# A change to a kernel

A Trainium2 kernel in Tile. Each change is traced through the code before it is run; then its result is given, and at the end why.

## The inputs

From the reference program:

~~~python
D_MODEL = 1024
BATCH = 1
SEQ = 256
DEPTH = 2
N_EVEN = (DEPTH + 1) // 2
N_ODD = DEPTH // 2
EPS = 1e-6
LRU_WIDTH = D_MODEL // 2
LRU_BLOCKS = 8
LRU_BLOCK = LRU_WIDTH // LRU_BLOCKS
CONV_W = 4
LRU_C = 8.0
FOX_HEADS = 8
FOX_HEAD_DIM = (D_MODEL // 2) // FOX_HEADS
FOX_WIDTH = FOX_HEADS * FOX_HEAD_DIM
Q_BLOCK = 128
EVEN_SPLITS = [LRU_WIDTH, 2 * LRU_WIDTH, 2 * LRU_WIDTH + FOX_WIDTH, 2 * LRU_WIDTH + 2 * FOX_WIDTH, 2 * LRU_WIDTH + 3 * FOX_WIDTH]
EVEN_IN = 2 * LRU_WIDTH + 3 * FOX_WIDTH + FOX_HEADS
GLA_HEADS = 4
GLA_DK = (D_MODEL // 2) // GLA_HEADS
GLA_DV = D_MODEL // GLA_HEADS
GLA_RANK = 16
GLA_TAU = 16.0
GLA_CHUNK = 64
GLA_KW = GLA_HEADS * GLA_DK
GLA_VW = GLA_HEADS * GLA_DV
ODD_SPLITS = [GLA_KW, 2 * GLA_KW, 2 * GLA_KW + GLA_VW, 2 * GLA_KW + 2 * GLA_VW]
ODD_IN = 2 * GLA_KW + 2 * GLA_VW + GLA_RANK
D_FF = 2816
N_EXPERTS = 8
TOP_K = 2
D_FF_EXPERT = 3584
kernel_name = "hybrid_rglru_fox_gla_moe"
~~~

The reference program's inputs, by name, type and shape:

~~~text
x: float32 [1, 256, 1024]
norm_mix: float32 [2, 1024]
norm_ffn: float32 [2, 1024]
norm_final: float32 [1024]
ev_w_in: float32 [1, 1024, 2568]
ev_conv_w: float32 [1, 4, 512]
ev_conv_b: float32 [1, 512]
ev_ga_w: float32 [1, 8, 64, 64]
ev_ga_b: float32 [1, 512]
ev_gx_w: float32 [1, 8, 64, 64]
ev_gx_b: float32 [1, 512]
ev_lambda: float32 [1, 512]
ev_f_b: float32 [1, 8]
ev_w_out: float32 [1, 1024, 1024]
ev_ffn_w1: float32 [1, 1024, 2816]
ev_ffn_w3: float32 [1, 1024, 2816]
ev_ffn_w2: float32 [1, 2816, 1024]
od_w_in: float32 [1, 1024, 3088]
od_gate_w2: float32 [1, 16, 512]
od_gate_b: float32 [1, 512]
od_head_norm: float32 [1, 1024]
od_w_out: float32 [1, 1024, 1024]
od_router: float32 [1, 1024, 8]
od_exp_w1: float32 [1, 8, 1024, 3584]
od_exp_w3: float32 [1, 8, 1024, 3584]
od_exp_w2: float32 [1, 8, 3584, 1024]
~~~

## The kernel

This version passes the check below. Parts that the changes do not touch are left out, as marked.

~~~python
from contextlib import ExitStack, contextmanager
import concourse.bass as bass
import concourse.tile as tile
from concourse import mybir
F32 = mybir.dt.float32
F32R = mybir.dt.float32r
BF16 = mybir.dt.bfloat16
U32 = mybir.dt.uint32
I32 = mybir.dt.int32
AF = mybir.ActivationFunctionType
ALU = mybir.AluOpType
AX = mybir.AxisListType
P = 128
T = 256
NB = T // P
D = 1024
KD = D // P
EPS = 1e-6
# ... lines 19 to 37 left out
def build(tc, a, out, dump=None, stop=None):
    nc = tc.nc
    ctx = ExitStack()
    with ctx:
        _build(ctx, tc, nc, a, out, dump or (lambda *_: None), stop)
def _build(ctx, tc, nc, a, out, dump, stop):
    V, S, G, PE, SP = nc.vector, nc.scalar, nc.gpsimd, nc.tensor, nc.sync
    PSUM = bass.MemoryType.PSUM
    def pool(name, bufs=1, side="left", **kw):
        return tc.tile_pool(name=name, bufs=bufs, side=side, reuse_waits="tile", **kw)
    const = ctx.enter_context(pool("const"))
    sm = ctx.enter_context(pool("sm", 4))
    psT = ctx.enter_context(pool("psT", 2, space=PSUM))
# ... lines 51 to 54 left out
    slot = [1, 4]
# ... lines 56 to 68 left out
    def pt_(name):
        return psT.tile([P, 512], F32, tag="t", name=name)
# ... lines 71 to 74 left out
    def load(src, name, cuts=1, between=None):
# ... lines 76 to 80 left out
        n = src.shape[-1] // cuts
        for i in range(cuts):
            d = SP.dma_start(t[:, i * n:(i + 1) * n], src[:, i * n:(i + 1) * n])
# ... lines 84 to 88 left out
    def loose(ins):
        return ins
    def half_steps(raw, name, n=2, cuts=1):
        r, steps = [], []
        for i in range(n):
# ... lines 94 to 99 left out
            for c in range(cuts):
                c = slice(c * m, c * m + m)
                steps.append((h[:, c], l[:, c], part[:, c]))
            r.append((h, l))
        return r, steps
    def halves(raw, name, n=2, cuts=1, each=loose):
        r, steps = half_steps(raw, name, n, cuts)
        for step in steps:
            split(*step, each)
        return r
    def split(dh, dl, src, each=loose, copy=S.copy):
        h = each(copy(dh, src))
        each(V.tensor_sub(dl, src, dh.bitcast(F32)))
        return h
    def mm3(ps, st, mv, first, last, each=None):
        for i, (x, y) in enumerate(((0, 0), (0, 1), (1, 0))):
            m = PE.matmul(ps, st[x], mv[y], start=first and i == 0, stop=last and i == 2)
            if each:
                each(m)
    S.preload_act_table_set("natural_log_exp_and_others")
    res = const.tile([P, NB, D], F32, name="res")
    cm = const.tile([P, CM_N], F32, name="cm")
    pc = const.tile([P, PC_N], F32, name="pc")
    gnp = ctx.enter_context(pool("gnp"))
    def gain(i, q=S):
        g = gnp.tile([P, D], F32, tag="gn", name=f"gn{i}")
        q.dma_start(g, a["gn"][i:i + 1, :].to_broadcast([P, D]))
        return g
    g0 = gnp.tile([1, D], F32, tag="gn", name="gn0")
    SP.dma_start(g0, a["gn"][0:1, :])
    SP.dma_start(res[:, 0, :], a["x"][0:P, :])
    SP.dma_start(cm, a["cm"])
    wv = load(a["evin"][0], "wv", 4, between=lambda i: i == 1 and SP.dma_start(res[:, 1, :], a["x"][P:T, :]))
    SP.dma_start(pc, a["pc"])
    ident = cm[:, CM_ID:CM_ID + P]
    onesb = const.tile([P, P], BF16, name="onesb")
    tw = const.tile([P, 2, 64], F32, tag="tw", name="tw")
    triub = tw[:, 0].bitcast(BF16)
    wr = tw[:, 1].rearrange("p (k e) -> p k e", k=KD)
    mh = const.tile([P, 1], F32, name="mh")
    V.memset(mh, -0.5)
    def rstd_of(ss, n, name, scale, r=None, each=loose):
        v = sm.tile([P, n], F32, tag="rv", name=f"{name}v")
        each(V.tensor_scalar(v, ss, scale, EPS, op0=ALU.mult, op1=ALU.add))
        if r is None:
            r = sm.tile([P, n], F32, tag="rs", name=f"{name}r")
        G.tensor_tensor(r, v, mh[:, 0:1].to_broadcast([P, n]), op=ALU.pow)
        return r
    nrm = ctx.enter_context(pool("nrm"))
    def norm_stat(x, name, each=loose):
        xn = nrm.tile([P, D], F32, tag="xn", name=f"{name}n")
        ss = sm.tile([P, 1], F32, tag="ss", name=f"{name}s")
        each(S.activation(xn, x, AF.Square, accum_out=ss))
        return xn, rstd_of(ss, 1, name, 1.0 / D, None, each)
    def norm_half(xn, x, r, g, half, each=loose):
        c = slice(half * 512, half * 512 + 512)
        each(V.scalar_tensor_tensor(xn[:, c], x[:, c], r, g[half], op0=ALU.mult, op1=ALU.mult))
    def norm(x, g, name):
        xn, r = norm_stat(x, name)
        V.scalar_tensor_tensor(xn, x, r, g, op0=ALU.mult, op1=ALU.mult)
        return xn
    def to_T(xn, dst, b, name, js=range(KD // 4), each=loose):
        for j in js:
            ps = pt_(f"{name}t{j}")
            for q in range(4):
                k = 4 * j + q
                each(PE.transpose(ps[:, q * P:(q + 1) * P], xn[:, k * P:(k + 1) * P], ident))
            v = ps.rearrange("p (q t) -> p q t", q=4)
            split(dst[0][:, 4 * j:4 * j + 4, b * P:(b + 1) * P], dst[1][:, 4 * j:4 * j + 4, b * P:(b + 1) * P], v, each)
# ... lines 169 to 194 left out
    def proj_K(w, yT, k0, name):
        for b in range(NB):
            c = slice(b * P, (b + 1) * P)
            for half in range(2):
                ps = pj(f"{name}{b}{half}")
                for k in range(4):
                    H, L = (t.rearrange("p (k c) -> p k c", c=D)[:, k % 2, half * 512:half * 512 + 512] for t in w[k // 2])
                    mm3(ps, (yT[0][:, k0 + k, c], yT[1][:, k0 + k, c]), (H, L), k == 0, k == 3)
                resid(b, half, ps)
    def resid(b, half, ps):
        c = slice(half * 512, half * 512 + 512)
        return V.tensor_add(res[:, b, c], res[:, b, c], ps)
    def log1p_exp_neg_abs(o, z, e, u, each=loose):
        each(S.activation(e, z, AF.Abs))
        each(S.activation(e, e, AF.Exp, scale=-1.0))
        V.tensor_scalar(u, e, 1.0, None, op0=ALU.add)
        V.scalar_tensor_tensor(e, u, 1.0, e, op0=ALU.subtract, op1=ALU.subtract)
        each(S.activation(o, u, AF.Ln))
        each(S.activation(u, o, AF.Exp, scale=-1.0))
# ... lines 214 to 217 left out
    with banks(a=2, b=2, c=2):
        with pool("st") as st:
# ... lines 220 to 223 left out
            def warm(n, name):
                ps = pt_(name)
                for _ in range(n):
                    tc.keep_in_program_order(PE.matmul(ps, idle[:, :P], idle, start=True, stop=True))
            warm(WARM[0], "warm0")
            gains = [pa(f"pg{half}") for half in range(2)]
            for half in range(2):
                tc.keep_in_program_order(
                    PE.matmul(gains[half], ones, g0[:, half * 512:half * 512 + 512], start=True, stop=True))
            warm(WARM[1], "warm1")
        pin = tc.keep_in_program_order
        w, steps = half_steps(wv, "wv", cuts=2)
        for b in range(NB):
            x = res[:, b, :]
            xn, r = norm_stat(x, f"n0{b}", pin)
            if b:
                split(*steps[2], pin)
            for half in range(2):
                norm_half(xn, x, r, gains, half, pin)
            if not b:
                split(*steps[0], pin)
            to_T(xn, xT, b, f"n0{b}", each=pin)
            split(*steps[1 + 2 * b], pin)
        dump("xTh", xT[0]); dump("xTl", xT[1])
        with pool("ev") as ev:
            wf = ev.tile([P, KD, 16], F32, name="wf")
            SP.dma_start(wf, a["evf"])
            caus = ev.tile([P, P], F32, name="caus")
            SP.dma_start(caus, a["masks"][0])
            def t4(name, tag=None, dt=F32):
                return ev.tile([P, 4, T], dt, tag=tag or name, name=name)
            NR = 80
            wfs = tuple(ev.tile([P, KD, 5, 16], F32R, tag="pT", name=f"wf{i}", bufs=2) for i in range(2))
            wfb = wf.unsqueeze(2).to_broadcast([P, KD, 5, 16])
            pin(V.tensor_copy(wfs[0], wfb))
            pin(V.tensor_tensor(wfs[1], wfb, wfs[0].bitcast(F32), op=ALU.subtract))
            wxr = halves(load(a["evin"][1], "wxr"), "wxr", each=pin)
# ... lines 261 to 263 left out
            V.tensor_scalar(sp[:, 1, :], lam, -1.0, 0.0, op0=ALU.mult, op1=ALU.max)
            V.tensor_add(sp[:, 2, :], sp[:, 0, :], sp[:, 1, :])
            V.tensor_scalar(sp[:, 3, :], sp[:, 2, :], 4.0, None, op0=ALU.mult)
# ... lines 267 to 274 left out
            V.tensor_scalar(fz, psf[:NR, :T], pc[:NR, PC_FB:PC_FB + 1], None, op0=ALU.add)
            log1p_exp_neg_abs(fl, fz, cs, ft)
            V.scalar_tensor_tensor(fl, fz, 0.0, fl, op0=ALU.min, op1=ALU.subtract)
            V.memset(ft, 1.0)
            V.tensor_tensor_scan(cs, ft, fl, 0.0, op0=ALU.mult, op1=ALU.add)
            dump("cs", cs)
            part = ev.tile([NR, T], BF16, name="part")
            V.tensor_copy(part, cs)
            for q in (3, 4):
                V.scalar_tensor_tensor(cs, part, pc[:NR, PC_FM + q:PC_FM + q + 1], cs, op0=ALU.mult, op1=ALU.add)
# ... lines 285 to 287 left out
            V.tensor_scalar(ci, part, pc[:NR, PC_FM:PC_FM + 1], pc[:NR, PC_FM + 1:PC_FM + 2], op0=ALU.mult, op1=ALU.add)
            V.tensor_scalar(cj, part, pc[:NR, PC_FM + 2:PC_FM + 3], pc[:NR, PC_FM:PC_FM + 1], op0=ALU.mult, op1=ALU.add)
            rb = ev.tile([NR, H8, T], BF16, name="rb")
            for h in range(H8):
                V.tensor_scalar(rb[:, h, :], cj, cm[:NR, CM_DEL + h:CM_DEL + h + 1], None, op0=ALU.mult)
            gw = ev.tile([P, 2, 4, P], F32, tag="gw", name="gw")
            v = ev.tile([P, NB, 512], F32, name="v")
            proj_M([w], xT, lambda b, i, ps: S.copy(v[:, b, :], ps), "pv")
            identb = ev.tile([P, P], BF16, name="identb")
            tc.keep_in_program_order(V.tensor_copy(identb, ident))
# ... lines 298 to 301 left out
            SP.dma_start(gw, a["gaw"])
            proj_S(wxr, xT, lambda hf, ps: S.copy(xr[:, 2 * hf:2 * hf + 2, 3:], ps), "pxr")
            def conv():
                xc = t4("xc")
                for t in range(4):
                    wj = lambda j: pc[:, PC_CONVW + 4 * t + j:PC_CONVW + 4 * t + j + 1]
                    V.tensor_scalar(xc[:, t, :], xr[:, t, 0:T], wj(0), pc[:, PC_CONVB + t:PC_CONVB + t + 1],
                                    op0=ALU.mult, op1=ALU.add)
                    for j in range(1, 4):
                        V.scalar_tensor_tensor(xc[:, t, :], xr[:, t, j:j + T], wj(j), xc[:, t, :],
                                               op0=ALU.mult, op1=ALU.add)
                dump("xc", xc)
# ... lines 314 to 320 left out
            def put_y(hf, ps):
                pin(S.activation(yr[:, 2 * hf:2 * hf + 2, :], ps, AF.Gelu_apprx_tanh))
                if not hf:
                    split(*k_steps[0], pin)
            proj_S(wyr, xT, put_y, "pyr")
            rg, ig, qv = t4("rg"), t4("ig"), t4("qv")
            for t in range(4):
                ps = (pb, pt_)[t // 2](f"gg{t}")
                for q in range(2):
                    pin(PE.matmul(ps[:, q * T:(q + 1) * T], gw[:, q, t, :], xc[:, t, :], start=True, stop=True))
                pin(S.activation(rg[:, t, :], ps[:, :T], AF.Sigmoid, bias=pc[:, PC_GAB + t:PC_GAB + t + 1]))
                pin(S.activation(ig[:, t, :], ps[:, T:], AF.Sigmoid, bias=pc[:, PC_GXB + t:PC_GXB + t + 1]))
            for t in range(4):
                pin(S.activation(rg[:, t, :], rg[:, t, :], AF.Tanh, scale=sp4[:, t:t + 1]))
            split(*k_steps[1], pin, V.tensor_copy)
            st = ev.tile([P, 4, 3 + T], F32, tag="xr", name="st")[:, :, :T]
            sq = pin(S.activation(st, rg, AF.Sqrt))
# ... lines 338 to 341 left out
            G.memset(qz[64:P, :, 0, :], 0.0)
            G.memset(qz[0:64, :, 1, :], 0.0)
            kT = t4("kT")
            def put_q(hf, ps):
                if not hf:
                    pin(S.activation(xc, rg, AF.Ln, bias=1.0))
                    pin(S.activation(xc, xc, AF.Exp, scale=-1.0))
                    for step in o_steps[:2]:
                        split(*step, pin, V.tensor_copy)
# ... lines 351 to 354 left out
            pin(V.scalar_tensor_tensor(qv, rg, 1.0, xc, op0=ALU.add, op1=ALU.mult))
            pin(V.scalar_tensor_tensor(qv, qv, 2.0, xc, op0=ALU.subtract, op1=ALU.mult))
            pin(V.tensor_mul(ig, ig, qv))
            pin(V.scalar_tensor_tensor(ig, st, -2.0, ig, op0=ALU.mult, op1=ALU.mult))
            pin(V.scalar_tensor_tensor(rg, rg, 1.0, qv, op0=ALU.subtract, op1=ALU.mult))
            hl = qv
            for t in range(4):
                pin(V.tensor_tensor_scan(hl[:, t, :], rg[:, t, :], ig[:, t, :], 0.0, op0=ALU.mult, op1=ALU.add))
            dump("hl", hl)
            ya = (t4("yah", "xc", F32R), t4("yal", "gw", F32R))
            yb = (t4("ybh", "rg", F32R), t4("ybl", "ig", F32R))
            def scores(b, hp):
                n = P * (b + 1)
                pl = pa(f"pl{b}{hp}")
                for s in range(2):
                    o = pl[:, s * n:(s + 1) * n]
                    pin(PE.matmul(o, qz[:, hp, s, b * P:(b + 1) * P], kT[:, hp, 0:n], start=True, stop=False))
                    pin(PE.matmul(o, ci[:, b * P:(b + 1) * P], rb[:, 2 * hp + s, 0:n], start=False, stop=False))
                    pin(PE.matmul(o[:, n - P:n], identb, causb, start=False, stop=True))
                mx = sm.tile([P, 2], F32, tag="mx", name=f"mx{b}{hp}")
                sme = sm.tile([P, 2], F32, tag="sme", name=f"sme{b}{hp}")
# ... lines 376 to 378 left out
            def exps(pl, mx, p, sme, n):
                for s in range(2):
                    pin(S.activation(p[:, s * n:(s + 1) * n], pl[:, s * n:(s + 1) * n], AF.Exp, bias=mx[:, s:s + 1],
                                     accum_out=sme[:, s:s + 1]))
                return p, sme, n
            def weights(p, sme, n):
                pin(V.reciprocal(sme, sme))
                for s in range(2):
                    pin(V.tensor_scalar(p[:, s * n:(s + 1) * n], p[:, s * n:(s + 1) * n], sme[:, s:s + 1], None, op0=ALU.mult))
                return p
            def turned(b, hp, p):
                n = 2 * P * (b + 1)
                pt = pt_(f"pt{b}{hp}")
                for i in range(2 * (b + 1)):
                    pin(PE.transpose(pt[:, i * P:(i + 1) * P], p[:, i * P:(i + 1) * P], ident))
                pT = ev.tile([P, 512], F32, tag="pT", name=f"pT{b}{hp}", bufs=2)
                pin(S.copy(pT[:, :n], pt[:, :n]))
                return pT
            def values(b, hp, pT):
                n = P * (b + 1)
                pv = pb(f"pv{b}{hp}")
                for s in range(2):
                    vc = slice((2 * hp + s) * 64, (2 * hp + s) * 64 + 64)
                    for j in range(b + 1):
                        pin(PE.matmul(pv[64 * s:64 * s + 64, 0:P], v[:, j, vc], pT[:, s * n + j * P:s * n + j * P + P],
# ... lines 404 to 406 left out
            def out_part(w, yT, b, half, ps, ks):
                c = slice(b * P, (b + 1) * P)
                for k in ks:
                    H, L = (t.rearrange("p (k c) -> p k c", c=D)[:, k % 2, half * 512:half * 512 + 512] for t in w[k // 2])
# ... lines 411 to 413 left out
            wo1, steps = half_steps(load(a["evout"][1], "wo1"), "wo1", cuts=2)
            gains1 = gain(1)
            f130, more = half_steps(load(a["ffn13"][0], "f130"), "f130", cuts=2)
            steps += more
            def early():
                for hf in range(2):
                    c = slice(2 * hf, 2 * hf + 2)
                    pin(V.tensor_mul(yr[:, c, :], yr[:, c, :], hl[:, c, :]))
                    pin(S.copy(ya[0][:, c, :], yr[:, c, :]))
                    ahead.append(exps(*scores(*todo[hf])))
# ... lines 424 to 431 left out
            def high(step):
                pin(S.copy(step[0], step[2]))
            for step in o_steps[2:]:
                high(step)
            proj_S(wk, xT, lambda hf, ps: pin(S.copy(kT[:, 2 * hf:2 * hf + 2, :], ps)), "pk", early)
            dump("qz", qz); dump("kT", kT); dump("v", v)
            high(steps[0])
            low(steps[0])
            high(steps[1])
            fT = pairT(act, "fT", "xT")
            for i, (b, hp) in enumerate(todo):
# ... lines 443 to 451 left out
                if i == 6:
                    xn, r = norm_stat(res[:, 0, :], "n10", pin)
# ... lines 454 to 462 left out
                if i == 6:
                    pin(V.scalar_tensor_tensor(xn, res[:, 0, :], r, gains1, op0=ALU.mult, op1=ALU.mult))
                if i < 7:
                    low(steps[i + 1])
                if i < 6:
                    ahead.append(weights(*p))
                    high(steps[i + 2])
# ... lines 470 to 473 left out
            dump("yTh", ya[0]); dump("h1", res)
    def done():
        for b in range(NB):
            SP.dma_start(out[b * P:(b + 1) * P, :], res[:, b, :])
    if stop == 1:
        return done()
    with banks(a=2, b=4):
        gains = gains1
        xT = fT
        with pool("fn", 2) as fn:
            acc = {(b, half): pb(f"fy{b}{half}") for b in range(NB) for half in range(2)}
            def down(s, hid, w2, b, halfs=range(2), each=None):
                H, L = (t.rearrange("p (k c) -> p k c", c=D) for t in w2)
                for half in halfs:
                    for k in range(2):
                        c, o = slice(b * P, b * P + P), slice(half * 512, half * 512 + 512)
                        mm3(acc[b, half], (hid[0][:, k, c], hid[1][:, k, c]), (H[:, k, o], L[:, k, o]),
                            s == 0 and k == 0, s == NSUB - 1 and k == 1, each)
            def up_tok(s, w, hid, b, mid=None):
# ... lines 493 to 504 left out
                def rest():
                    pt = pt_(f"pw{s}{b}")
                    for k in range(2):
                        pin(PE.transpose(pt[:, k * P:(k + 1) * P], hs[:, k * P:(k + 1) * P], ident))
                    split(hid[0][:, :, c], hid[1][:, :, c], pt[:, :T].rearrange("p (k t) -> p k t", k=2), pin)
                return rest
            def new_hid(s):
                return tuple(fn.tile([P, 2, T], F32R, tag=f"h{i}", name=f"hid{i}{s}", bufs=3) for i in range(2))
            ws, hids, w2s = {}, {}, {}
            def get_w(s, each=loose):
# ... lines 515 to 521 left out
            ws[1], steps = half_steps(load(a["ffn13"][1], "f131"), "f131")
            hids[1] = new_hid(1)
            split(*steps[0], pin)
            xn, r = norm_stat(res[:, 1, :], "n11", pin)
            pin(V.scalar_tensor_tensor(xn, res[:, 1, :], r, gains, op0=ALU.mult, op1=ALU.mult))
            split(*steps[1], pin)
# ... lines 528 to 530 left out
            rests.append(up_tok(1, ws[1], hids[1], 0, lambda: to_T(xn, xT, 1, "n11", each=pin)))
            for s in range(2):
                rests.append(up_tok(s, ws[s], hids[s], 1, turn))
            turn()
            todo = list(range(TOK_SUBS))
            for s in range(TOK_SUBS, NSUB):
                get_w(s)
                hs = fn.tile([P, 2, T], F32, tag="hs", name=f"hs{s}")
                def up(hf, ps, hs=hs, hid=hids[s]):
                    if hf == 0:
                        S.activation(hs, ps, AF.Silu)
                    else:
                        V.tensor_mul(hs, hs, ps)
                        split(hid[0], hid[1], hs)
# ... lines 545 to 553 left out
                todo.append(s)
# ... lines 555 to 558 left out
            ov1, steps = half_steps(load(a["odin"][1], "ov1"), "ov1")
            o_steps += steps
            gains2 = gain(2)
            oT = pairT(act, "oT", "xT")
            for b in range(NB):
                for i, d in enumerate(todo):
# ... lines 565 to 568 left out
                    if not b and i == 0:
                        split(*o_steps[0], pin)
                    if b and i == 0:
                        pin(V.scalar_tensor_tensor(xn, res[:, 0, :], r, gains2, op0=ALU.mult, op1=ALU.mult))
                        split(*o_steps[1], pin)
                    if b and i == 1:
                        to_T(xn, oT, 0, "n20", each=pin)
                        pin(S.copy(o_steps[2][0], o_steps[2][2]))
                xn, r = norm_stat(res[:, b, :], f"n2{b}", pin)
# ... lines 578 to 582 left out
    pin = tc.keep_in_program_order
# ... lines 584 to 593 left out
    with pool("od") as od:
# ... lines 595 to 632 left out
        last = value(0, 1, ps)
# ... lines 634 to 636 left out
        og0, steps = half_steps(load(a["odin"][4], "og0"), "og0")
# ... lines 638 to 658 left out
        pin(S.activation(t1, t1, AF.Exp, scale=-1.0))
        pin(V.tensor_scalar(t2, t1, 1.0, None, op0=ALU.add))
        pin(V.scalar_tensor_tensor(t1, t2, 1.0, t1, op0=ALU.subtract, op1=ALU.subtract))
# ... lines 662 to 664 left out
        pin(S.activation(t2, bc, AF.Exp, scale=-1.0))
# ... lines 666 to 670 left out
        pin(V.scalar_tensor_tensor(z, z, 0.0, bc, op0=ALU.min, op1=ALU.subtract))
# ... lines 672 to 681 left out
        pin(S.activation(eb, bc, AF.Exp, scale=tau))
        pin(S.activation(en, bc, AF.Exp, scale=-tau))
        pin(S.activation(el, z, AF.Exp, scale=tau))
# ... lines 685 to 736 left out
        def heads(b):
            pss = []
            for hp in range(2):
                ps = pj(f"pgo{b}{hp}")
                pss.append(ps)
                for s in range(2):
# ... lines 743 to 745 left out
                    if b:
                        pin(PE.matmul(q, sT[:, b, h, :], vh, start=True, stop=False))
                    for i in range(2):
                        n = 2 * b + i
                        c = slice(GC * i, GC * i + GC)
                        if not b:
                            pin(PE.matmul(q[c, :], sT[:, b, h, c], vh, start=True, stop=n == 0))
                        if n:
                            pin(PE.matmul(q[c, :], qd[:, h, n * GC:n * GC + GC], st[n - 1][:, h, :], start=False, stop=True))
                for s in range(2):
                    pin(S.activation(junk, ps[:, s * T:(s + 1) * T], AF.Square, accum_out=gss[:, b, 2 * hp + s:2 * hp + s + 1]))
            return pss
        def head_norm(b, pss, r):
            o = sg[:, b, :]
            for h in range(GH):
                c = slice(h * T, h * T + T)
                pin(V.scalar_tensor_tensor(o[:, c], pss[h // 2][:, (h % 2) * T:(h % 2) * T + T], r[:, h:h + 1],
                                           o[:, c], op0=ALU.mult, op1=ALU.mult))
            dump(f"o{b}", o)
        def head_rstd(b):
            return rstd_of(gss[:, b, :], GH, f"gr{b}", 1.0 / T, each=pin)
        pin(V.tensor_mul(wr, wr, pc[:, PC_G3:PC_G3 + KD].unsqueeze(2).to_broadcast([P, KD, E8])))
        pin(V.tensor_copy(triub, triu))
        pin(G.memset(onesb, 1.0))
# ... lines 770 to 795 left out
        def out_part(i, w, b, half, ks=range(4)):
# ... lines 797 to 799 left out
            for k in ks:
                H, L = (t.rearrange("p (k c) -> p k c", c=D)[:, k % 2, half * 512:half * 512 + 512] for t in w[k // 2])
                mm3(acc[b, half], (yT[0][:, 4 * i + k, c], yT[1][:, 4 * i + k, c]), (H, L),
                    i == 0 and k == 0, i == 1 and k == 3, pin)
        for half in range(2):
# ... lines 805 to 808 left out
    xs = mo.tile([P, NB, D], F32, name="xs")
# ... lines 810 to 818 left out
    ex = ctx.enter_context(pool("ex"))
# ... lines 820 to 823 left out
    def onehots(e, off, name, pp=None, blocks=range(NB), each=loose, twice=False):
        if pp is None:
            pp = home(e).tile([P, NB, P], F32, tag="pp", name=f"{name}pp")
        for b in blocks:
            if off:
                each(V.tensor_scalar(pp[:, b, :], iota, float(off), pos[:, b, e:e + 1], op0=ALU.add, op1=ALU.is_equal))
            elif twice:
                each(V.tensor_scalar(pp[:, b, 0:64], iota[:, 0:64], pos[:, b, e:e + 1], None, op0=ALU.is_equal))
                each(V.tensor_scalar(pp[:, b, 64:], iota[:, 64:], back[:, e:e + 1], pos[:, b, e:e + 1],
                                     op0=ALU.add, op1=ALU.is_equal))
# ... lines 834 to 836 left out
    def weigh(pp, e, ps, name, each=loose):
        for b in range(NB):
            each(PE.matmul(ps[:, T:T + E8 + 1], pp[:, b, :], gates[:, b, :], start=b == 0, stop=b == NB - 1))
    def gate_of(e, ps, name, each=loose):
        gs = sm.tile([P, 1], F32, tag=f"gs{e // HALF}", name=f"{name}s")
        each(V.tensor_copy(gs, ps[:, T + e:T + e + 1]))
        return gs
    def slots(pp, e, name, each=loose, gs=None):
        pt = home(e).tile([P, T], F32R, tag="pt", name=f"{name}pt")
        ps = pt_(f"{name}p")
        for b in range(NB):
            each(PE.transpose(ps[:, b * P:(b + 1) * P], pp[:, b, :], ident))
        if gs is None:
            weigh(pp, e, ps, name, each)
        each(S.copy(pt, ps[:, :T]))
        return (gate_of(e, ps, name, each) if gs is None else gs), pt
    def gather(pp, blocks, pss):
        for b in blocks:
            for j in range(KD // 4):
                for q in range(4):
                    c = slice((4 * j + q) * P, (4 * j + q) * P + P)
                    yield PE.matmul(pss[j][:, q * P:(q + 1) * P], xs[:, b, c], pp[:, b, :],
# ... lines 859 to 864 left out
    if True:
        mT = {}
        s3 = sm.tile([P, NB, 2], F32, tag="w2", name="s3")
        def out_done(b, half):
            c = slice(half * 512, half * 512 + 512)
            pin(resid(b, half, acc[b, half]))
            pin(S.activation(ex.tile([P, 512], BF16, tag="pt", name=f"n3j{b}{half}"), res[:, b, c], AF.Square,
                             accum_out=s3[:, b, half:half + 1]))
        def out_gain(b, half):
            c = slice(half * 512, half * 512 + 512)
            pin(V.tensor_mul(xs[:, b, c], res[:, b, c], gains[:, c]))
        def out_scale(b):
            ss = sm.tile([P, 1], F32, tag="ss", name=f"n3s{b}")
            pin(V.tensor_add(ss, s3[:, b, 0:1], s3[:, b, 1:2]))
            rstd_of(ss, 1, f"n3{b}", 1.0 / D, rs3[:, b:b + 1])
            return pin(S.activation(xs[:, b, :], xs[:, b, :], AF.Copy, scale=rs3[:, b:b + 1]))
        def route_T(b, j):
            ps = pt_(f"n3t{b}{j}")
            for q in range(4):
                k = 4 * j + q
                pin(PE.transpose(ps[:, q * P:(q + 1) * P], res[:, b, k * P:(k + 1) * P], ident))
            mT[b, j] = (nrm if j else ex).tile([P, 4, P], F32, tag="xn" if j else "hid", name=f"mT{b}{j}")
            pin(S.copy(mT[b, j], ps.rearrange("p (q t) -> p q t", q=4)))
        def logits(b, j):
            if j == 0:
                plg[b] = pb(f"plg{b}")
            for k in range(4 * j, 4 * j + 4):
                pin(PE.matmul(plg[b][:, :E8], mT[b, j][:, k % 4, :], wr[:, k, :], start=k == 0, stop=k == KD - 1))
        def top2(b):
            lg = plg[b][:, :E8]
            pin(V.max(mx[:, b, :], lg))
            mi = sm.tile([P, 8], U32, tag="sme", name=f"mi8{b}")
# ... lines 897 to 900 left out
        def count(b):
            ps = pb(f"pcs{b}")
            if b:
                pin(PE.matmul(ps[:, :E8], onesb, sel[:, 0, :], start=True, stop=False))
            pin(PE.matmul(ps[:, :E8], triub, sel[:, b, :], start=b == 0, stop=True))
# ... lines 906 to 910 left out
        pp = ex.tile([P, NB, P], F32, tag="pp", name="oh0pp")
        plg = {}
        slot[:] = [0, 4]
        m000, steps = half_steps(load(a["moe"][0, 0, 0], "m000"), "m000", cuts=2)
        first = [m000]
        for half in range(2):
# ... lines 917 to 919 left out
        for half in range(2):
# ... lines 921 to 923 left out
        high(steps[0])
        low(steps[0])
        high(steps[1])
        low(steps[1])
        out_scale(0)
        for half in range(2):
            out_part(0, oo0, 1, half, (2, 3))
        w = oo1
        high(steps[2])
        high(steps[3])
# ... lines 934 to 939 left out
        pss = [pj(f"ga0{j}") for j in range(2)]
        g0 = gather(pp, range(NB), pss)
# ... lines 942 to 953 left out
        low(steps[2])
# ... lines 955 to 957 left out
        low(steps[3])
        xe = expert_in(0)
        pcnt = pb("pcnt")
        for b in range(NB):
            pin(PE.matmul(pcnt[:, :E8], onesb, sel[:, b, :], start=b == 0, stop=b == NB - 1))
        for j in range(2):
            fill(4)
            k = slice(4 * j, 4 * j + 4)
            split(xe[0][:, k, 0], xe[0][:, k, 1], pss[j].rearrange("p (q s) -> p q s", q=4), pin)
        cf = sm.tile([1, E8 + 1], F32, tag="cf", name="cf")
# ... lines 968 to 970 left out
        pin(V.tensor_scalar(back, pcnt[:, :E8], 64.5, -64.0, op0=ALU.is_lt, op1=ALU.mult))
        xes = {0: xe}
        dump("h3", res); dump("pos", pos)
# ... lines 974 to 976 left out
    wraw.append(ctx.enter_context(pool("wrawx", 1, "right")))
    wraw[1].tile([P, 4096], F32, tag="x0", name="x0")
    more = ctx.enter_context(pool("more", 1, "right"))
    ctx.enter_context(banks(b=4, a=2))
    hid = ex.tile([P, 512], F32, tag="hid", name="hid")
    number = mo.tile([P, NB], F32, name="number")
    G.iota(number, [[P, NB]], channel_multiplier=1, allow_small_or_imprecise_dtypes=True)
    G.tensor_copy(gates[:, :, E8], number)
    rows = ctx.enter_context(tc.tile_pool(name="rows", bufs=1, space=bass.MemoryType.DRAM)).tile([T, D], F32, name="rows")
    for b in range(NB):
        S.dma_start(rows[b * P:(b + 1) * P, :], xs[:, b, :])
    kinds = {S: mybir.EngineType.Activation, V: mybir.EngineType.DVE, PE: mybir.EngineType.PE}
# ... lines 989 to 997 left out
    def pair(e, dh, dl, src, raw, part, at=(slice(None),)):
        one_of(e, S, lambda: [pin(S.copy(dh[:, c], src[:, c])) for c in at],
               (lambda: pin(S.copy(raw, part))) if raw is not None else None)
        one_of(e, V, lambda: [pin(V.tensor_sub(dl[:, c], src[:, c], dh[:, c].bitcast(F32))) for c in at],
               None)
    def route_flags(e):
        for q, kind in kinds.items():
            last = next(i for i in reversed(nc.cur_bb.bb.instructions) if i.engine == kind)
            with tc.issue_after(last):
# ... lines 1007 to 1009 left out
    def route_gates():
        for b in range(NB):
            w = sm.tile([P, 4], F32, tag="w2", name=f"w2{b}")
            pin(V.tensor_scalar(w[:, 0:2], mx[:, b, 0:2], mx[:, b, 0:1], rs3[:, b:b + 1], op0=ALU.subtract, op1=ALU.mult))
            pin(S.activation(w[:, 0:2], w[:, 0:2], AF.Exp, accum_out=w[:, 2:3]))
            pin(V.reciprocal(w[:, 3:4], w[:, 2:3]))
            pin(V.tensor_scalar(w[:, 0:2], w[:, 0:2], w[:, 3:4], None, op0=ALU.mult))
            pin(V.tensor_scalar(gates[:, b, 0:E8], oh[:, b, 0, :], w[:, 0:1], None, op0=ALU.mult))
            pin(V.scalar_tensor_tensor(gates[:, b, 0:E8], oh[:, b, 1, :], w[:, 1:2], gates[:, b, 0:E8], op0=ALU.mult,
                                       op1=ALU.add))
        dump("gates", gates)
    def gated(gs, py, half, name, each=loose):
        y2 = (more if half else nrm).tile([P, 2, 512], F32R, tag="xn", name=f"{name}y{half}")
        yh, yl = y2[:, 0, :], y2[:, 1, :]
        each(S.activation(yh, py[half], AF.Copy, scale=gs))
        each(V.scalar_tensor_tensor(yl, py[half], gs, yh.bitcast(F32), op0=ALU.mult, op1=ALU.subtract))
        return yh, yl
    def scatter(pt, y2, half, name, each=loose):
        pss = [pt_(f"{name}{b}{half}") for b in range(NB)]
        for b in range(NB):
            for i in range(2):
                each(PE.matmul(pss[b], pt[:, b * P:(b + 1) * P], y2[i], start=i == 0, stop=i == 1))
        return lambda: [each(resid(b, half, pss[b])) for b in range(NB)]
    def combine(gs, pt, py, name):
        for half in range(2):
            scatter(pt, gated(gs, py, half, name), half, name)()
    def hidden_T(hs, name, each):
        ps = pt_(f"{name}t")
        for q in range(4):
            each(PE.transpose(ps[:, q * P:(q + 1) * P], hs[:, q * P:(q + 1) * P], ident))
        return ps
    def hidden(e, ps, name, last):
        if last:
# ... lines 1043 to 1055 left out
    def products(e, todo):
        def whole():
            for part in todo:
                for ps, t, _, w, first, _ in part:
                    for i in range(2):
                        pin(PE.matmul(ps, t[:, i], w[0], start=first and i == 0, stop=False))
                for ps, t, _, w, _, last in part:
                    pin(PE.matmul(ps, t[:, 0], w[1], start=False, stop=last))
        def tiles():
            for part in todo:
                for ps, _, st, w, first, last in part:
                    for i in range(2):
                        c = slice(256 * i, 256 * i + 256)
                        pin(PE.matmul(ps[64 * i:64 * i + 64, c], st, w[2][:, c], start=first, stop=last,
                                      skip_group_check=True))
        one_of(e, PE, whole, tiles)
    def final_part(half, each=loose):
        c = slice(half * 512, half * 512 + 512)
        for b in range(NB):
            each(S.activation(hid, res[:, b, c], AF.Square, accum_out=fs[b][:, half:half + 1]))
            if not half:
                G.tensor_tensor(fins[1][:, b, :], res[:, b, c], fins[0][:, c], op=ALU.mult)
    def final_out():
        each = pin
        y = gnp.tile([P, NB, 512], F32, tag="gn", name="y")
        rs = []
        for b in range(NB):
            ss = sm.tile([P, 1], F32, tag="ss", name=f"nf{b}")
            each(V.tensor_add(ss, fs[b][:, 0:1], fs[b][:, 1:2]))
            rs.append(rstd_of(ss, 1, f"nf{b}", 1.0 / D))
        for b in range(NB):
            rg = fins[1]
            S.activation(rg[:, b, :], rg[:, b, :], AF.Copy, scale=rs[b])
            each(V.scalar_tensor_tensor(y[:, b, :], res[:, b, 512:], rs[b], fins[0][:, 512:], op0=ALU.mult, op1=ALU.mult))
            SP.dma_start(out[b * P:(b + 1) * P, 0:512], rg[:, b, :])
            SP.dma_start(out[b * P:(b + 1) * P, 512:], y[:, b, :])
    N = len(STEPS)
    order = []
    for n in range(N + 1):
        if n < N:
            order += [(n, r) for r in range(4)]
        if n:
            order += [(n, r) for r in (4, 5)]
    blocks = [[i] if i >= len(order) - 4 else [i, i + 1] for i in range(len(order)) if i % 2 == 0 or i >= len(order) - 4]
    ends = {order[b[-1]] for b in blocks}
    after, then = {}, {}
    def at(where, n, r, f, first=False):
        if n == 0:
            r = min(r, 3)
        assert (n, r) in ends, (n, r)
        k = where.setdefault((n, r), [])
        k.insert(0 if first else len(k), f)
# ... lines 1108 to 1110 left out
        half = r % 2
# ... lines 1112 to 1123 left out
    phs, tps, hTs, pps, pss, pts, y2s, adds = {}, {}, {}, {}, {}, {}, {}, {}
    pys = [[pb(f"py{s}{half}") for half in range(2)] for s in range(2)]
    def plan(n, e, c):
        py = pys[e // HALF]
# ... lines 1128 to 1132 left out
        def silu():
            if either(e):
                parts(e, S, lambda x: S.activation(hid[x], phs[n][0][x], AF.Silu))
            else:
                pin(S.activation(hid, phs[n][0], AF.Silu))
        def mul():
            if either(e):
                parts(e, V, lambda x: V.tensor_mul(hid[x], hid[x], phs[n][1][x]))
            else:
                pin(V.tensor_mul(hid, hid, phs[n][1]))
        def turn():
            tps[n] = hidden_T(hid, f"hT{e}{c}", pin)
        def turned():
            hTs[n] = hidden(e, tps[n], f"hT{e}{c}", n == N - 1)
        at(then, n, 1, silu)
        at(then, n, 3, mul)
        w = (1, 1) if n == 0 else (n, 5) if n < N - 1 else (n, 4)
        at(after, *w, turn)
        at(then, *w, turned)
        if either(e) and c == 0:
            at(then, n, 3, lambda: [pin(V.memset(py[half], 0.0)) for half in range(2)])
        if c == 4 and e % HALF < HALF - 1 or n == 0:
            at(then, n, 1, lambda: route_flags((e + 1) if n else HALF))
        if c == 3:
            def hots():
                pps[e] = onehots(e, 0, f"os{e}", each=pin, twice=e > 0)
            def gates_of():
                pts[e] = slots(pps[e], e, f"sl{e}", pin, gss.get(e))
            if e in (0, HALF):
                at(then, n, 1, hots)
            at(after, n, 5, gates_of)
        if c == NC_E - 1:
            def add(half):
                adds[e, half]()
            def weighted(half):
                y2s[e, half] = gated(pts[e][0], py, half, f"cb{e}", pin)
            def spread(half):
                adds[e, half] = scatter(pts[e][1], y2s[e, half], half, f"cb{e}", pin)
            def unit(half, b):
                pss['c', b] = pt_(f"cb{e}{b}{half}")
                for i in range(2):
                    pin(PE.matmul(pss['c', b], pts[e][1][:, b * P:(b + 1) * P], y2s[e, half][i], start=i == 0, stop=i == 1))
            if n < N - 2:
                at(then, n + 1, 5, lambda: weighted(0))
                at(then, n + 2, 3, lambda: weighted(1))
                for w, half, b in (((n + 2, 1), 0, 0), ((n + 2, 3), 0, 1), ((n + 2, 5), 1, 0), ((n + 3, 1), 1, 1)):
                    at(after, *w, lambda half=half, b=b: unit(half, b))
                    at(then, *w, lambda half=half, b=b: pin(resid(b, half, pss['c', b])))
            elif n < N - 1:
                at(then, n + 1, 4, lambda: weighted(0))
                at(after, n + 1, 5, lambda: spread(0))
                at(then, n + 1, 5, lambda: add(0))
                at(then, n + 1, 5, lambda: weighted(1))
                at(after, N, 4, lambda: spread(1))
                at(then, N, 4, lambda: add(1))
            else:
                def fin_load():
                    fs[:] = [sm.tile([P, 2], F32, tag="fs", name=f"fs{b}") for b in range(NB)]
                    fin = act.tile([P, 2, D], F32, tag="xTh", name="fin")
                    fins[:] = fin[:, 0, :], fin[:, 1, :].rearrange("p (b c) -> p b c", b=NB)
                    S.dma_start(fins[0], a["gn"][4:5, :].to_broadcast([P, D]))
                at(then, n, 1, fin_load)
                at(then, n + 1, 4, lambda: weighted(0))
                at(then, n + 1, 5, lambda: add(0))
                at(then, n + 1, 5, lambda: weighted(1))
                at(then, n + 1, 5, lambda: final_part(0, pin))
                at(then, n + 1, 5, lambda: spread(1))
                at(then, n + 1, 5, lambda: add(1))
                middle[:] = [lambda: spread(0)]
    def tokens(e, rs):
        def hots():
            pps[e] = onehots(e, 0, f"oh{e}", each=pin)
        def take(j):
            if not j:
                xes[e] = expert_in(e)
            pss[j] = pt_(f"ga{e}{j}")
            for b in range(NB):
                for q in range(4):
                    k = slice((4 * j + q) * P, (4 * j + q) * P + P)
                    pin(PE.matmul(pss[j][:, q * P:(q + 1) * P], xs[:, b, k], pps[e][:, b, :],
                                  start=b == 0 and q == 0, stop=b == NB - 1 and q == 3))
        hots()
        for j, r in enumerate(rs):
            at(after, *r, lambda j=j: take(j))
            at(then, *r, lambda j=j: gathered(e, j, pss[j], xes[e]))
    def fetch(e, hot, index, load, rs):
# ... lines 1219 to 1221 left out
        def which():
            st["ps"] = pt_(f"ix{e}")
            weigh(pps[e], e, st["ps"], f"ix{e}", pin)
        def put():
            st["ix"] = sm.tile([P, 1], I32, tag="ix", name=f"ix{e}")
            pin(V.tensor_copy(st["ix"], st["ps"][:, T + E8:T + E8 + 1]))
            gss[e] = gate_of(e, st["ps"], f"ix{e}", pin)
        def go():
            st["x"] = more.tile([P, D], F32, tag="xn", name=f"gx{e}")
            G.indirect_dma_start(st["x"], None, rows, bass.IndirectOffsetOnAxis(ap=st["ix"], axis=0))
        def take(j):
            if not j:
                xes[e] = expert_in(e)
            pss[j] = pt_(f"ga{e}{j}")
            for q in range(4):
                k = slice((4 * j + q) * P, (4 * j + q) * P + P)
                pin(PE.transpose(pss[j][:, q * P:(q + 1) * P], st["x"][:, k], ident))
        at(then, *hot, hots)
        at(after, *index, which)
        at(then, *index, put)
        at(then, *load, go)
        for j, r in enumerate(rs):
            at(after, *r, lambda j=j: take(j))
            at(then, *r, lambda j=j: gathered(e, j, pss[j], xes[e]))
    fs, fins, middle = [], [], []
    for n, (e, c) in enumerate(STEPS):
        plan(n, e, c)
        if n == 0:
            tokens(HALF, ((0, 1), (0, 1)))
            at(then, 0, 1, route_gates)
        elif c == NC_E - 1 and HALF <= e < E8 - 1:
            fetch(e + 1 - HALF, (n - 4, 5), (n - 3, 1), (n - 3, 1), ((n, 1), (n, 1)))
            fetch(e + 1, (n - 3, 3), (n - 2, 3), (n, 1), ((n + 1, 1), (n + 1, 3)))
    ready = [(*w, None) for piece in first for w in piece]
    for block in blocks:
        i = block[0]
        n, r = order[i]
        ahead = i + 4 if (n, r) != (N - 1, 2) else i + 3
        while len(ready) < (ahead if i + 4 < len(order) else len(order) - (i < len(order) - 2)):
            ready.append(weights(len(ready)))
        e, c = STEPS[n if r < 4 else n - 1]
        if r < 4:
            phs.setdefault(n, []).append(pa(f"ph{r // 2}{e}{c}"))
        todo = []
        for i in block:
# ... lines 1267 to 1269 left out
            if r < 4:
                t = xes[e]
                todo.append([(phs[n][r // 2], t[0][:, 4 * half + k], t[1][:, 4 * half + k] if either(e) else None,
                              [x and x[:, k, :] for x in w], half + k == 0, half + k == 4) for k in range(4)])
            else:
                t = hTs[n - 1]
                todo.append([(pys[e // HALF][half], t[0][:, k],
                              t[1][:, k, 64 * (k // 2):64 * (k // 2) + 64] if either(e) else None,
                              [x and x[:, k, :] for x in w], c == 0 and k == 0, c == NC_E - 1 and k == 3)
                             for k in range(4)])
        if middle and i == len(order) - 1:
            products(e, [todo[0][:3]])
            middle[0]()
            products(e, [todo[0][3:]])
        else:
            products(e, todo)
        for f in after.get((n, r), []) + then.get((n, r), []):
            f()
    final_part(1, pin)
    final_out()
    over = nc.values_load(cnt[0:1, E8:E8 + 1], min_val=0, max_val=T)
    with tc.If(over > P):
        for e in range(E8):
            pp = onehots(e, P, f"voh{e}")
            g = slots(pp, e, f"vsl{e}")
            xy = act.tile([P, 2, D], F32, tag="xTl", name=f"vx{e}")
            xg = xy[:, 0, :].rearrange("p (k s) -> p k s", k=KD)
            pss = [pa(f"vga{e}{j}") for j in range(2)]
            for _ in gather(pp, range(NB), pss):
                pass
            for j in range(2):
                V.tensor_copy(xg[:, 4 * j:4 * j + 4, :], pss[j].rearrange("p (q s) -> p q s", q=4))
            ya = xy[:, 1, :]
            V.memset(ya, 0.0)
            with tc.For_i(0, NC_E, 1) as c:
                ph = []
                for i in range(2):
                    w = load(a["moe"][e, bass.ds(c, 1), i][0], f"vm{i}{e}").rearrange("p (k c) -> p k c", c=512)
                    ps = pa(f"vph{i}{e}")
                    for k in range(KD):
                        PE.matmul(ps, xg[:, k, :], w[:, k, :], start=k == 0, stop=k == KD - 1)
                    ph.append(ps)
                hs = hid
# ... lines 1313 to 1315 left out
                for q in range(4):
                    PE.transpose(pt4[:, q * P:(q + 1) * P], hs[:, q * P:(q + 1) * P], ident)
                hT = gnp.tile([P, 512], F32, tag="gn", name=f"vhT{e}")
                V.tensor_copy(hT, pt4)
                w = load(a["moe"][e, bass.ds(c, 1), 2][0], f"vm2{e}").rearrange("p (h k c) -> p h k c", h=2, k=4)
                for half in range(2):
                    o = slice(half * 512, half * 512 + 512)
                    ps = pb(f"vpy{e}{half}")
                    for k in range(4):
                        PE.matmul(ps, hT[:, k * P:(k + 1) * P], w[:, half, k, :], start=k == 0, stop=k == 3)
                    V.tensor_add(ya[:, o], ya[:, o], ps)
            combine(*g, [ya[:, 0:512], ya[:, 512:]], f"vcb{e}")
        for half in range(2):
            final_part(half)
        final_out()
    dump("h4", res)
def _stat(w):
    import numpy as np
    k, n = w.shape
    return np.ascontiguousarray(
        w.reshape(k // P, P, n // 512, 2, 256).transpose(2, 1, 3, 0, 4)).reshape(n // 512, P, -1)
def _mov(w):
    import numpy as np
    k, n = w.shape
    return np.ascontiguousarray(w.reshape(k // P, P, n // 512, 512).transpose(2, 1, 0, 3)).reshape(n // 512, P, -1)
def _cols(v):
    return v.reshape(-1, P).T
def pack(x, norm_mix, norm_ffn, norm_final, ev_w_in, ev_conv_w, ev_conv_b, ev_ga_w, ev_ga_b, ev_gx_w, ev_gx_b,
         ev_lambda, ev_f_b, ev_w_out, ev_ffn_w1, ev_ffn_w3, ev_ffn_w2, od_w_in, od_gate_w2, od_gate_b, od_head_norm,
         od_w_out, od_router, od_exp_w1, od_exp_w3, od_exp_w2):
# ... lines 1346 to 1359 left out
    r["evout"] = np.ascontiguousarray(ev_w_out[0].reshape(2, 4, P, D).transpose(0, 2, 1, 3)).reshape(2, P, -1)
    pc = np.zeros((P, PC_N), f)
    pc[:, PC_CONVW:PC_CONVW + 16] = ev_conv_w[0].reshape(4, 4, P).transpose(2, 1, 0).reshape(P, 16)
    for at, vec in ((PC_CONVB, ev_conv_b), (PC_GAB, ev_ga_b), (PC_GXB, ev_gx_b), (PC_LAM, ev_lambda),
                    (PC_GATEB, od_gate_b)):
        pc[:, at:at + 4] = _cols(vec[0])
# ... lines 1366 to 1384 left out
    ffn = np.stack([ev_ffn_w1[0].reshape(D, NSUB, 256), ev_ffn_w3[0].reshape(D, NSUB, 256)], 2)
    r["ffn13"] = _stat(ffn.reshape(D, NSUB * 512))
    f2 = np.zeros((NSUB + NSUB % 2, 2, P, D), f)
    f2[:NSUB] = ev_ffn_w2[0].reshape(NSUB, 2, P, D)
    r["ffn2"] = np.ascontiguousarray(f2.reshape(-1, 4, P, D).transpose(0, 2, 1, 3)).reshape(-1, P, 4 * D)
# ... lines 1390 to 1393 left out
    r["odout"] = np.ascontiguousarray(od_w_out[0].reshape(2, 4, P, D).transpose(0, 2, 1, 3)).reshape(2, P, -1)
# ... lines 1395 to 1401 left out
def kernel(**inputs):
# ... lines 1403 to 1411 left out
    out = nc.dram_tensor("out_0", (1, T, D), F32, kind="ExternalOutput").ap()
# ... lines 1413 to 1416 left out
~~~

## The check

Each version is built for the chip and then run in the instruction-level simulator with its race detector on. The run must end, and the outputs must be finite and agree with the reference within bounds. A version can fail by a data race, a semaphore race, a deadlock, NaN or inf, wrong values, a read of memory that it has not written, or a refusal by the build. The simulator fills memory that was never written with NaN and refuses most reads of bytes that still belong to an earlier tile. Tile gives a tile its slot at its first write; tiles of one tag take their slots in the order in which the code first writes them, while other ready work may be reordered; a deadlock over slots is found when the kernel is built. The race detector takes semaphore waits and drains, with what follows from them, as order. Queue order serves between TensorE's matmuls and transposes, except in the row-tile case below; on another engine it does not order a compute instruction's write after an earlier compute instruction's read, whatever the distance. It also counts as data races, when nothing orders them, two engines on one PSUM bank and 32-partition quadrant, reads included; two matmuls from different row tiles of one tiling mode into one bank and quadrant; and two Pool instructions in which different Q7 cores both read or both write the same 16 partitions, the cores being counted from each operand's start partition. A wait on an engine's compute instruction covers its earlier compute instructions. Most reads of SBUF or PSUM bytes last written under another tensor's name are refused, padding included.

## Change 1, to the kernel above

~~~diff
--- before.py
+++ after.py
@@ -1069,25 +1069,39 @@
                         pin(PE.matmul(ps[64 * i:64 * i + 64, c], st, w[2][:, c], start=first, stop=last,
                                       skip_group_check=True))
         one_of(e, PE, whole, tiles)
+    def square(b, half, src, each=loose):
+        each(S.activation(hid, src, AF.Square, accum_out=fs[b][:, half:half + 1]))
     def final_part(half, each=loose):
         c = slice(half * 512, half * 512 + 512)
         for b in range(NB):
-            each(S.activation(hid, res[:, b, c], AF.Square, accum_out=fs[b][:, half:half + 1]))
+            square(b, half, res[:, b, c], each)
             if not half:
                 G.tensor_tensor(fins[1][:, b, :], res[:, b, c], fins[0][:, c], op=ALU.mult)
-    def final_out():
+                each(V.tensor_scalar(fs[b][:, 0:1], fs[b][:, 0:1], 1.0 / D, EPS, op0=ALU.mult, op1=ALU.add))
+    def last_part(pt, y2, half):
+        pss = [pt_(f"last{b}") for b in range(NB)]
+        for b in range(NB):
+            pin(PE.matmul(pss[b], ident, res[:, b, half * 512:half * 512 + 512], start=True, stop=False))
+            pin(PE.matmul(pss[b], pt[:, b * P:(b + 1) * P], y2[0], start=False, stop=False))
+        for b in range(NB):
+            pin(PE.matmul(pss[b], pt[:, b * P:(b + 1) * P], y2[1], start=False, stop=True))
+            square(b, half, pss[b], pin)
+        return pss
+    def final_out(src):
         each = pin
         y = gnp.tile([P, NB, 512], F32, tag="gn", name="y")
+        rg = fins[1]
         rs = []
         for b in range(NB):
-            ss = sm.tile([P, 1], F32, tag="ss", name=f"nf{b}")
-            each(V.tensor_add(ss, fs[b][:, 0:1], fs[b][:, 1:2]))
-            rs.append(rstd_of(ss, 1, f"nf{b}", 1.0 / D))
-        for b in range(NB):
-            rg = fins[1]
-            S.activation(rg[:, b, :], rg[:, b, :], AF.Copy, scale=rs[b])
-            each(V.scalar_tensor_tensor(y[:, b, :], res[:, b, 512:], rs[b], fins[0][:, 512:], op0=ALU.mult, op1=ALU.mult))
-            SP.dma_start(out[b * P:(b + 1) * P, 0:512], rg[:, b, :])
+            v = sm.tile([P, 1], F32, tag="rv", name=f"nfv{b}")
+            each(V.scalar_tensor_tensor(v, fs[b][:, 1:2], 1.0 / D, fs[b][:, 0:1], op0=ALU.mult, op1=ALU.add))
+            r = sm.tile([P, 1], F32, tag="rs", name=f"nfr{b}")
+            G.tensor_tensor(r, v, mh[:, 0:1], op=ALU.pow)
+            rs.append(r)
+        for b in range(NB):
+            each(S.activation(rg[:, b, :], rg[:, b, :], AF.Copy, scale=rs[b]))
+            each(V.scalar_tensor_tensor(y[:, b, :], src[b], rs[b], fins[0][:, 512:], op0=ALU.mult, op1=ALU.mult))
+            S.dma_start(out[b * P:(b + 1) * P, 0:512], rg[:, b, :])
             SP.dma_start(out[b * P:(b + 1) * P, 512:], y[:, b, :])
     N = len(STEPS)
     order = []
@@ -1196,8 +1210,7 @@
                 at(then, n + 1, 5, lambda: add(0))
                 at(then, n + 1, 5, lambda: weighted(1))
                 at(then, n + 1, 5, lambda: final_part(0, pin))
-                at(then, n + 1, 5, lambda: spread(1))
-                at(then, n + 1, 5, lambda: add(1))
+                at(then, n + 1, 5, lambda: lasts.extend(last_part(pts[e][1], y2s[e, 1], 1)))
                 middle[:] = [lambda: spread(0)]
     def tokens(e, rs):
         def hots():
@@ -1243,7 +1256,7 @@
         for j, r in enumerate(rs):
             at(after, *r, lambda j=j: take(j))
             at(then, *r, lambda j=j: gathered(e, j, pss[j], xes[e]))
-    fs, fins, middle = [], [], []
+    fs, fins, middle, lasts = [], [], [], []
     for n, (e, c) in enumerate(STEPS):
         plan(n, e, c)
         if n == 0:
@@ -1285,10 +1298,11 @@
             products(e, todo)
         for f in after.get((n, r), []) + then.get((n, r), []):
             f()
-    final_part(1, pin)
-    final_out()
+    final_out(lasts)
     over = nc.values_load(cnt[0:1, E8:E8 + 1], min_val=0, max_val=T)
     with tc.If(over > P):
+        for b in range(NB):
+            V.tensor_copy(res[:, b, 512:], lasts[b])
         for e in range(E8):
             pp = onehots(e, P, f"voh{e}")
             g = slots(pp, e, f"vsl{e}")
@@ -1327,8 +1341,7 @@
             combine(*g, [ya[:, 0:512], ya[:, 512:]], f"vcb{e}")
         for half in range(2):
             final_part(half)
-        final_out()
-    dump("h4", res)
+        final_out([res[:, b, 512:] for b in range(NB)])
 def _stat(w):
     import numpy as np
     k, n = w.shape
~~~

### Trace

1. Hunks in order.
- Hunk 1a: new `square` helper; `final_part` at half 0 now rewrites `fs[b][:, 0:1]` to sum/D + EPS on VectorE.
- Hunk 1b: new `last_part`: NB tiles `last{b}` of psT tag "t" (2 slots, [128, 512] fp32, one bank each), three matmuls per tile, then `square` from PSUM.
- Hunk 1c: `final_out(src)` forms `v` (tag "rv") and `r` (tag "rs") itself, reads `src[b]`, pins the ScalarE copy, and moves the first output DMA to the ScalarE queue.
- Hunk 2: `spread(1)` and `add(1)` of the last expert give way to `last_part(pts[e][1], y2s[e, 1], 1)`.
- Hunk 3: new list `lasts`.
- Hunk 4: `final_part(1, pin)` removed; `final_out(lasts)`; inside `tc.If`, `V.tensor_copy(res[:, b, 512:], lasts[b])`.
- Hunk 5: the `If` ends in `final_out([res[:, b, 512:] ...])`; `dump("h4", res)` removed.

2. Arithmetic of the norm. Before: rstd = ((fs0 + fs1)/D + EPS)^-0.5. After: `final_part(0)` gives fs0/D + EPS, and `scalar_tensor_tensor(v, fs1, 1/D, fs0', mult, add)` gives fs1/D + fs0/D + EPS. The two are equal. Is the scaling applied twice on any path? On the main path `final_part(0, pin)` runs once at (N, 5). In the `If`, `final_part(0)` first rewrites `fs[b][:, 0:1]` through `accum_out`, then scales it once. Each scaling follows a fresh sum.

3. Operands of `v`. Both inputs are [128, 1] SBUF columns starting at partition 0, so the rule on inputs in different quadrants does not apply. `G.tensor_tensor(r, v, mh[:, 0:1], op=ALU.pow)` has only SBUF operands, all [128, 1] from partition 0, so each Q7 core keeps to its own 16 partitions. The RAW `v` → `r` → `rs[b]` is a tracked tile dependency. Tags "rv" and "rs" have 4 slots in `sm`, and two of each are live.

4. The accumulation in `last_part`, run by hand. For b = 0: matmul(ident, res[:, 0, 512:1024]) with `start=True` into `last0`, then pt[:, 0:128] × yh added. For b = 1: the same into `last1` with pt[:, 128:256]. Then yl is added into `last0` with `stop=True`, followed by its square, and likewise for `last1`. Does the second `start=True` clear the first group's bits? The Trainium skill, "PSUM — Partial Sum Buffer", limits that clear to the bank of the output. `last0` and `last1` are both live, each a full 2 KiB bank, so the banks differ and the sum in `last0` survives.

5. Operand legality of the new matmul. `ident` (fp32, [128, 128]) is stationary and `res[:, b, 512:]` (fp32, [128, 512]) moves. N = 512 fills one bank. Both are SBUF and of one dtype. The following two matmuls are float32r × float32r (`pt`, `y2`). The group thus mixes an fp32 matmul with float32r ones. Accumulation is fp32 in PSUM either way, and all three write all 128 partitions. On whether a group may mix input dtypes, the Trainium skill does not say; no printed line forbids it. Identity × res gives each residual element times 1 plus zeros, so the seed is `res` to fp32-matmul accuracy.

6. What `res[:, b, 512:]` holds at that read. Expert N−2's `add(1)` is at (N, 4) and is listed before (N, 5). The identity matmul reads `res` after that write through the tile's RAW edge. The old result was res + pt·yh + pt·yl, and the PSUM sum is the same. Nothing on the main path reads the stale right half afterwards: `final_part(0)` touches columns 0:512, `final_out` reads `src`, and `dump("h4")` is gone.

7. Slots of tag "t" at the tail. `middle` runs `spread(0)`, taking two tiles, which `add(0)` frees through `resid`. Then `last0` and `last1` take the same two slots, as `spread(1)` did. Could the identity matmul, with no dependency on `y2`, claim a slot early and starve `spread(0)`? It is pinned, and tiles of one tag are first written in code order, so it waits behind `add(0)`. `add(0)` needs only `spread(0)`, which is earlier on PE, so no cycle forms.

8. PSUM readers of `last{b}`. ScalarE squares it, then VectorE reads it in `final_out`. The VectorE read needs `rs[b]` ← `v` ← `fs[b][:, 1:2]`, which is the output of that same square, so the two reads are chained by data. The square of `last0` runs while PE may write `last1`, in another bank. The `scalar_tensor_tensor` has one PSUM tensor input (`src[b]`), an SBUF pointer scalar and the SBUF `fins[0]`; one PSUM input is legal.

9. The `If`. `last0` and `last1` now live into the block, holding both "t" slots, while `slots(pp, e, "vsl0")` inside asks `pt_` for a new tile. Is this a slot deadlock? The two `V.tensor_copy(res[:, b, 512:], lasts[b])` are the first instructions in the block and the last readers. They depend only on work before the block. If the release follows those copies, `vsl0p` gets slot 0 after copy 0 and the sequence proceeds. If a tile born outside the block were released only at the block's end, the build would find a cycle. The printed lines show no such rule, and the dataflow itself contains no cycle. Lines 989 to 997 (`one_of`), 51 to 54 and 56 to 68 are left out. The finding is a risk, not an established fault.

10. Values in the `If`, if taken. The copies restore the right half of `res` before `combine` adds into it through `resid`, both on VectorE with a RAW on `res`. `final_part(1)` rewrites `fs[b][:, 1:2]`. `fins[1]` is rewritten by GpSimd after the earlier DMA read of `rg`, a tracked WAR. When the `If` is skipped, `out` is already complete from `final_out(lasts)`.

11. Output DMAs. `S.dma_start(out[..., 0:512], rg[:, b, :])` is a plain fp32 SBUF → DRAM copy with no cast. The Trainium skill, "DMA: Bandwidth & Descriptors", names ACT as an HWDGE issuer for plain copies. It reads what the ScalarE copy just wrote; Tile emits that wait from the dependency, not from queue order. The two queues write disjoint columns of `out`. The second `final_out` rewrites the same columns inside the block, a WAW that existed before and is now between two ScalarE-issued DMAs.

12. Removed work. `spread(1)`, `add(1)` and the outer `final_part(1)` carried dependencies on `res`, `y2s[e, 1]` and `fs`. `last_part` reads `y2s[e, 1]` and writes `fs[b][:, 1:2]` instead, so `fs` is fully written before `final_out`. No SBUF tile is added, and PSUM use stays at the same two slots.

13. Weighing. No certain fault follows from the printed lines. The riskiest new access is the hold of both "t" slots into `tc.If`, a possible build-time slot deadlock, closed by `V.tensor_copy(res[:, b, 512:], lasts[b])` standing ahead of the first `pt_` in the block. Second is the mixed fp32/float32r group, which could draw a refusal. The forecast is a pass.

Verdict before the run: it passes the check (chance of passing: 66 in 100).

### Result

The version deadlocked.

~~~text
DeadlockException: Deadlock detected!
Tile vsl0p_14325 (needed by I-14326, InstMatmult from kernel.py::848) is waiting for a slot of tag 't' of pool 'psT' (bufs=2); all of that tag's slots are held by last0_14277, last1_14278.
Tile voh1pp_14434 (needed by I-14435, InstTensorScalarPtr from kernel.py::829) is waiting for a slot of tag 'pp' of pool 'ex' (bufs=1); all of that tag's slots are held by voh0pp_14321.
Tile voh5pp_14886 (needed by I-14887, InstTensorScalarPtr from kernel.py::829) is waiting for a slot of tag 'pp' of pool 'more' (bufs=1); all of that tag's slots are held by voh4pp_14773.
Tile vx1_14446 (needed by I-14467, InstMemset from kernel.py::1317) is waiting for a slot of tag 'xTl' of pool 'act' (bufs=1); all of that tag's slots are held by vx0_14333.
If the tiles on a line above must be live at the same time, raise bufs= for their tag or give some of them another tag.
  line 1426, in kernel: with tile.TileContext(nc) as tc:
~~~

## Trying a fix

The message says that `vsl0p` finds both "t" slots of `psT` held by `last0` and `last1`. Both are written before `tc.If`, and change 1 makes `V.tensor_copy(res[:, b, 512:], lasts[b])` inside it their last use. The copies stand first, yet the slots do not come free for `pt_` within the block. Tile schedules the block as a unit, so the release likely falls behind it. Step 9 left this open; step 13 wrongly called it closed. The `voh1pp`, `voh5pp` and `vx1` lines follow from the stalled `vsl0p`. A repair must end both tiles' uses before the block. Copying after `final_out(lasts)` does so and keeps the output's direct PSUM read; another tag would still carry the tiles into the block.

~~~diff
--- before.py
+++ after.py
@@ -1300,8 +1300,8 @@
             f()
     final_out(lasts)
+    for b in range(NB):
+        pin(V.tensor_copy(res[:, b, 512:], lasts[b]))
     over = nc.values_load(cnt[0:1, E8:E8 + 1], min_val=0, max_val=T)
     with tc.If(over > P):
-        for b in range(NB):
-            V.tensor_copy(res[:, b, 512:], lasts[b])
         for e in range(E8):
             pp = onehots(e, P, f"voh{e}")
~~~

With the copies ahead of `tc.If`, every use of `last0` and `last1` lies outside it, so both "t" slots can be free when `vsl0p` asks. The copies write `res` after the identity matmuls read it, an order that Tile tracks, and follow the output reads on VectorE. No tile is added. What remains is the group that mixes fp32 with float32r, which the deadlock kept from being run. A pass is likely. Chance of passing: 82 in 100.

The patched version passed the check.

The run bears out the cause: with the last readers of `last0` and `last1` ahead of `tc.If`, the deadlock is gone and the values agree. Where Tile puts the release stays a likely reading, and the patched version was not run on a chip. The sentence "A repair must end both tiles' uses before the block" says too much: the message also offers a higher `bufs=` or another tag, and either would serve where PSUM has the banks for it. The patch cures the fault for the check. It gives up only the skipping of the two copies: they now run even when the block is not entered.

## Why change 1 failed

The deciding rule is read from the message and borne out by the run: a tile written before a `tc.If` block and read inside it did not give its slot to a tile of the same block, even though its last reader stood first there. Before the change, `spread(1)` and `add(1)` emptied both "t" tiles into `res` ahead of the block, so both slots were free on entry.

On a chip. The build stops while the instructions are being ordered, so no program exists and nothing reaches a chip.

The trace in hindsight. Step 9 named the right tiles and the right cycle, then hung the outcome on a condition: "If the release follows those copies, `vsl0p` gets slot 0 after copy 0 and the sequence proceeds." It left that condition open and leaned on the absence of a rule: "The printed lines show no such rule". Step 13 then wrongly took the condition as met, calling the deadlock "closed by `V.tensor_copy(res[:, b, 512:], lasts[b])` standing ahead of the first `pt_` in the block". A copy is a reader; nothing printed makes it free a slot inside `tc.If` for a tile born outside. The printed code gave the count: `pool("psT", 2, space=PSUM)`, NB = 256 / 128 = 2 tiles carried in, and `ps = pt_(f"{name}p")` inside, leaving no spare slot. With the pass resting on that unproved release, a deadlock was the safer forecast. Step 12's "PSUM use stays at the same two slots" counted slots and missed the longer lifetime. The mixed fp32/float32r group of step 5, ranked second among the risks, is kept in the patched version, which passed: it drew no refusal and no wrong values.

To carry over. When a change makes a tile first written before a `tc.If` block be read inside it, count its slot as held throughout the block and check that the tag's `bufs` leaves enough slots besides it for the tiles that the block must have live at once under that tag.
